# A change to a kernel

A Trainium2 kernel in raw Bass. Each change is traced through the code before it is run; then its result is given, and at the end why.

## The inputs

From the reference program:

~~~python
D_MODEL = 1024
BATCH = 1
SEQ = 128
DEPTH = 2
DEC_BATCH = 1
DEC_SEQ = 256
PAST_LEN = 128
GRID_W = 64
EPS = 1e-6
NEG_BIG = -1e30
ATTN_QBLK = 128
A_HEADS = 4
A_DIM = 32
ROPE_BASE = 10000.0
B_HEADS = 4
B_DK = 64
B_DV = 64
B_CHUNK = 32
C_HEADS = 4
C_DIM = 64
NA_WIN_H = 8
NA_WIN_W = 16
NA_QW = 16
NA_KW = NA_QW + NA_WIN_W
D_GROUPS = 4
D_GROUP_DIM = 64
A_W = A_HEADS * 2 * A_DIM
B_KW = B_HEADS * B_DK
B_VW = B_HEADS * B_DV
C_W = C_HEADS * C_DIM
D_W = D_GROUPS * D_GROUP_DIM
MIX_W = A_W + B_VW + C_W + D_W
PROJ_SPLITS = (A_W, A_W, A_W, B_KW, B_KW, B_KW, B_VW, B_VW, C_W, C_W, C_W, D_W)
PROJ_W = 3 * A_W + 3 * B_KW + 2 * B_VW + 3 * C_W + D_W
N_EXPERTS = 16
N_GROUPS = 4
TOP_K = 2
D_EXPERT = 512
kernel_name = "hybrid_dit_prefix_step"
_drawn_inputs = setup_inputs
def setup_inputs(seed: int = 0) -> dict:
    key = jax.random.key(seed)
    ks = jax.random.split(key, 26)
    f32 = jnp.float32
    nrm = lambda k, shape, s: jax.random.normal(k, shape, f32) * s
    return {
        "x_prompt": nrm(ks[0], (BATCH, SEQ, D_MODEL), 1.0),
        "x_sample": nrm(ks[1], (DEC_BATCH, DEC_SEQ, D_MODEL), 1.0),
        "cache_diff_k": nrm(ks[2], (DEC_BATCH, DEPTH, A_HEADS, PAST_LEN, 2 * A_DIM), 1.0),
        "cache_diff_v": nrm(ks[3], (DEC_BATCH, DEPTH, A_HEADS, PAST_LEN, 2 * A_DIM), 1.0),
        "cache_na_k": nrm(ks[4], (DEC_BATCH, DEPTH, C_HEADS, PAST_LEN, C_DIM), 1.0),
        "cache_na_v": nrm(ks[5], (DEC_BATCH, DEPTH, C_HEADS, PAST_LEN, C_DIM), 1.0),
        "state_hgrn": nrm(ks[6], (DEC_BATCH, DEPTH, 2, B_HEADS, B_DK, B_DV), 0.5),
        "c": nrm(ks[7], (DEC_BATCH, D_MODEL), 1.0),
        "c_ctx": nrm(ks[8], (D_MODEL,), 1.0),
        "norm1_g": 1.0 + nrm(ks[9], (DEPTH, D_MODEL), 0.05),
        "norm2_g": 1.0 + nrm(ks[10], (DEPTH, D_MODEL), 0.05),
        "ada_w": nrm(ks[11], (DEPTH, D_MODEL, 6 * D_MODEL), 0.5 * D_MODEL ** -0.5),
        "ada_b": nrm(ks[12], (DEPTH, 6 * D_MODEL), 0.02),
        "w_in": nrm(ks[13], (DEPTH, D_MODEL, PROJ_W), D_MODEL ** -0.5),
        "w_out": nrm(ks[14], (DEPTH, MIX_W, D_MODEL), MIX_W ** -0.5),
        "diff_lambda": nrm(ks[15], (DEPTH, 4, A_DIM), 0.1),
        "diff_subln_g": 1.0 + nrm(ks[16], (DEPTH, 2 * A_DIM), 0.05),
        "hgrn_lb_logits": nrm(ks[17], (DEPTH, 2, B_KW), 0.5),
        "hgrn_norm_g": 1.0 + nrm(ks[18], (DEPTH, B_DV), 0.05),
        "na_rpb": nrm(ks[19], (DEPTH, C_HEADS, 2 * NA_WIN_H - 1, 2 * NA_WIN_W - 1), 0.5),
        "router_w": nrm(ks[20], (D_MODEL, N_EXPERTS), D_MODEL ** -0.5),
        "router_b": nrm(ks[21], (N_EXPERTS,), 0.01),
        "moe_w_gate": nrm(ks[22], (DEPTH, N_EXPERTS, D_MODEL, D_EXPERT), D_MODEL ** -0.5),
        "moe_w_up": nrm(ks[23], (DEPTH, N_EXPERTS, D_MODEL, D_EXPERT), D_MODEL ** -0.5),
        "moe_w_down": nrm(ks[24], (DEPTH, N_EXPERTS, D_EXPERT, D_MODEL), D_EXPERT ** -0.5),
        "final_norm_g": 1.0 + nrm(ks[25], (D_MODEL,), 0.05),
    }
def setup_inputs(seed=0):
    import zlib
    import numpy as np
    out = dict(_drawn_inputs(seed))
    spreads = {}
    factors = {'state_hgrn': 8.0, 'hgrn_norm_g': 4.049}
    for name, (base, spread) in spreads.items():
        noise = np.random.default_rng([zlib.crc32(name.encode()), seed]).standard_normal(out[name].shape)
        drawn = base * np.exp(spread * noise) if base else spread * noise
        out[name] = __import__('jax').numpy.asarray(drawn.astype(out[name].dtype))
    for name, factor in factors.items():
        out[name] = (out[name] * factor).astype(out[name].dtype)
    return out
~~~

## The kernel

This version passes the check below. Parts that the changes do not touch are left out, as marked.

~~~python
import math
from contextlib import ExitStack
import numpy as np
import concourse.bass as bass
from concourse import mybir
F32 = mybir.dt.float32
U32 = mybir.dt.uint32
ALU = mybir.AluOpType
ACT = mybir.ActivationFunctionType
AX = mybir.AxisListType.X
P = 128
D = 1024
KC = D // P
L = 2
NT = 3
T = NT * P
H = 4
HP = 2
GRID_W = 64
EPS = 1e-6
NE = 16
FE = 512
FC = FE // P
BANKS = 8
SLOTS = 4
# ... lines 26 to 29 left out
DCOLS = 2 * NLEV * P + 4 * P + 2
TINY = 2.0 ** -60
RPB_H, RPB_W = 15, 31
# ... lines 33 to 48 stand in the diff
UNITS = [(t, hp) for t in range(NT) for hp in range(HP)]
ATT = ([("A", 0, h) for h in range(H)] + [("C", 0, h) for h in range(H)]
       + [(m, t, h) for m in "AC" for t in (1, 2) for h in range(H)])
BSLOTS = 2 * len(UNITS)
NSLOT_PROJ = 8
LAST_A = max(i for i, (m, _, _) in enumerate(ATT) if m == "A")
NORM_B, NORM_A = 3, LAST_A + 5
AQ, AK, AV, BV, BG, CV, DU = 0, 256, 512, 768, 1024, 1280, 1536
PTOK = 1792
def filler_jobs(l, at):
# ... lines 59 to 61 left out
    b = BETWEEN[l]
    return ([("row", *b[n])] if n < len(b) else []) + ([("mod", *b[n - 1])] if n else [])
def filler(l, at):
    kind, i = at
    n = i - NSLOT_PROJ if kind == "B" else BSLOTS - NSLOT_PROJ + (i - 1) // 3
# ... lines 67 to 72 stand in the diff
        jobs += [("row", l, j)] + ([("mod", *blocks[n - 1])] if n else [])
    return jobs + [("mod", *blocks[-1])]
def b_jobs(l, n):
    u, h2 = n // 2, n % 2
    jobs = [("kd", l, u)] if h2 == 0 else []
    jobs += [("gram", l, u, h2, g) for g in range(4)] + ([("kv", l, u)] if h2 == 0 else [])
    return jobs + filler_jobs(l, ("B", n))
# ... lines 80 to 95 stand in the diff
        if i < len(ATT):
            jobs += [("sc", l, i, m) for m in range(2 if ATT[i][0] == "A" else 1)]
        if 0 <= i - 2 < len(ATT):
            jobs += [("pT", l, i - 2)]
        if i >= 3:
            jobs += [("ao", l, i - 3)]
# ... lines 102 to 110 stand in the diff
    for l in range(L):
        for job in layer_jobs(l):
# ... lines 113 to 120 left out
def hybrid_step(nc, x_prompt, x_sample, cache_diff_k, cache_diff_v, cache_na_k, cache_na_v, state_hgrn, ada_w, ada_b,
# ... lines 122 to 125 left out
    with ExitStack() as ctx:
# ... lines 127 to 131 left out
        x = sb("x", [P, NT, D])
        hT = sb("hT", [P, KC, T])
        gate = sb("gate", [P, 2, D])
        big = sb("big", [P, 7168])
        dbuf = sb("dbuf", [P, 2 * DCOLS])
        bbuf = sb("bbuf", [P, 3852])
        mprod = sb("mprod", [P, 8, P])
        attT = sb("attT", [P, len(UNITS) * 2, P])
# ... lines 140 to 158 left out
        rtmp = sb("rtmp", [P, 512])
        small = sb("small", [P, 320])
        ps = ctx.enter_context(nc.psum_tensor("ps", [P, BANKS, 512], F32))
        def carve(buf, at, *shape):
            names = "abcde"[:len(shape)]
            v = buf[:, at:at + int(np.prod(shape))]
            if len(shape) == 1:
                return v
            return v.rearrange(f"p ({' '.join(names)}) -> p {' '.join(names)}", **dict(zip(names, shape)))
        def strided(v, offset, *dims):
            return bass.AP(v.tensor, v.offset + offset, [list(v.ap[0])] + [list(d) for d in dims])
        tok = carve(big, 0, NT, PTOK)
        cqT = carve(big, NT * PTOK, HP, T)
        ckT = carve(big, NT * PTOK + HP * T, HP, 4 * P)
        xn = carve(big, 0, NT, D)
        htok = carve(big, 0, NT, D)
        ybuf = carve(big, NT * D, 2, D)
        sS = carve(big, NT * D + 2 * D, FE)
        zb = carve(big, NT * D + 2 * D + FE, FE)
        yr = carve(big, 0, NT, 2, D)
        junk = carve(big, 2 * NT * D, D)
        qT = carve(bbuf, 0, HP, T)
# ... lines 181 to 186 left out
        Z = carve(dbuf, 0, 2, HP, T)
        E = carve(dbuf, 2 * HP * T, 2, HP, T)
        F = carve(dbuf, 4 * HP * T, 2, HP, T)
        dec = [dbuf[:, u * DCOLS:(u + 1) * DCOLS] for u in range(2)]
        prob = carve(dbuf, 0, 2, 2, T)
        wmix = carve(dbuf, 4 * T, 2, T)
        scb = carve(dbuf, 6 * T, 2, T)
        wT = carve(dbuf, 8 * T, 2, T)
        oB = carve(dbuf, 10 * T, NT * H, 64)
        squares = carve(mprod[:, :, :].rearrange("p a b -> p (a b)"), 0, NT * H, 64)
        xg = carve(dbuf, 0, 2, D)
        hTg = carve(dbuf, 2 * D, KC, P)
# ... lines 199 to 209 stand in the diff
            o[0] += int(np.prod(shape))
            return v
# ... lines 212 to 266 left out
        landed = [sem(f"slot{s}_landed") for s in range(SLOTS)]
        d_x, d_const, d_par, d_row, d_out = (sem(n) for n in ("x_landed", "consts_landed", "params_landed", "rows_landed", "outputs_stored"))
        d_st, d_y = sem("scan_states_stored"), sem("y_stored")
# ... lines 270 to 288 left out
        s_rope, s_bias, s_mx, s_pr, s_w = (sem(n) for n in ("rope_done", "bias_masked", "neg_max_ready", "c_latent_probs_ready", "weights_ready"))
# ... lines 290 to 292 left out
        def bank(job, i=0):
            b, nth = place[job]
            return b, nth + i
        def begin(pe, job, i=0):
# ... lines 297 to 300 left out
        def ready(eng, job, i=0):
            b, nth = bank(job, i)
            eng.wait_ge(full[b], nth)
            return ps[:, b, :]
        def moved(eng, job, i=0):
            b, nth = bank(job, i)
            eng.wait_ge(free[b], nth)
        def release(eng, ins, job, i=0):
            b, nth = bank(job, i)
            ins.then_inc(free[b], 1)
            eng.wait_ge(free[b], nth)
        last_job = {}
# ... lines 313 to 319 stand in the diff
        EXPERT_LAST = ["a", "u", "dn1"]
        def exponents(eng, step, l, u):
            t, hp = UNITS[u]
            c2, out = C2[:, hp, t, :], dec[u % 2]
            for n, m in enumerate(LEVELS):
                M, nb = 2 * m, P // (2 * m)
                ref = strided(c2, m, [129, 2], [M, nb], [0, m])
                right, left = (strided(c2, 1 + o_, [P, 2], [M, nb], [1, m]) for o_ in (m, 0))
                step(eng.tensor_tensor(strided(out, n * 2 * P + m, [P, 2], [M, nb], [1, m]), right, ref, ALU.subtract))
                step(eng.tensor_tensor(strided(out, n * 2 * P, [P, 2], [M, nb], [1, m]), ref, left, ALU.subtract))
            at = NLEV * 2 * P
            step(eng.tensor_copy(out[:, at:at + P], c2[:, 1:129]))
            step(eng.tensor_copy(out[:, at + 3 * P:at + 4 * P], c2[:, 129:257]))
            step(eng.tensor_scalar(out[:, at + P:at + 2 * P], c2[:, 129:257], -1.0, c2[:, 257:258], ALU.mult, ALU.add))
            step(eng.tensor_scalar(out[:, at + 2 * P:at + 3 * P], c2[:, 1:129], -1.0, c2[:, 128:129], ALU.mult, ALU.add))
            eng.tensor_copy(out[:, at + 4 * P:at + 4 * P + 2], strided(c2, 128, [129, 2])).then_inc(s_diff, 1)
            eng.wait_ge(s_diff, l * len(UNITS) + u + 1)
# ... lines 337 to 348 left out
        def _(sp):
            sp.dma_start(par[:, :], params).then_inc(d_par, 16)
            for l in range(L):
# ... lines 352 to 372 left out
                def expert_block(e, i, q, first):
                    slot = (len(PRE[l]) + q) % SLOTS
# ... lines 375 to 383 left out
                    sp.dma_start(dst, src).then_inc(landed[slot], 16)
# ... lines 385 to 393 left out
                with sp.If(n_ov > 0):
                    with sp.Fori(0, n_ov) as r:
                        e = sp.value_load(ovt[0:1, bass.ds(r + 1, 1)], min_val=0, max_val=NE - 1)
                        for q, view in enumerate((gview, uview, dview)):
                            dst = ring[:, q, :].rearrange("p (k n) -> p k n", k=(KC, KC, FC)[q])
# ... lines 399 to 407 left out
        def _(pool):
# ... lines 409 to 421 left out
            for l in range(L):
# ... lines 423 to 425 left out
                    pool.dma_start(cachek[:, n, :, :], src[0, l].rearrange("h p d -> p h d")).then_inc(d_cache, 16)
                for hp in range(HP):
# ... lines 428 to 435 stand in the diff
                    pool.wait_ge(d_st, 16 * HP * 2 * l)
                    pool.wait_ge(d_out, 16 * 4 * l)
                qk = tok[:, 1:3, 0:512]
                for t in range(2):
                    v = qk[:, t, :].rearrange("p (g r) -> p g r", r=32)
                    pr = qk[:, t, :].rearrange("p (g r two) -> p g r two", r=16, two=2)
                    rr = rtmp[:, :].rearrange("p (g r two) -> p g r two", r=16, two=2)
                    sn = ropes[:, t, :].unsqueeze(1).broadcast_to([P, 16, 16])
                    step(pool.tensor_tensor(rr[:, :, :, 0], pr[:, :, :, 1], sn, ALU.mult))
                    step(pool.tensor_tensor(rr[:, :, :, 1], pr[:, :, :, 0], sn, ALU.mult))
                    step(pool.tensor_tensor(v, v, ropec[:, t, :].unsqueeze(1).broadcast_to([P, 16, 32]), ALU.mult))
# ... lines 447 to 457 stand in the diff
                    for qt in range(2):
                        for r2 in range(2):
# ... lines 460 to 466 left out
                moved(pool, ("cvdu", l, 0))
                for dst, c0 in ((new_diff_k, AK), (new_diff_v, AV), (new_na_v, CV)):
                    pool.dma_start(dst[0, l].rearrange("h p d -> p h d"),
                                   tok[:, 0, c0:c0 + 256].rearrange("p (h d) -> p h d", h=H)).then_inc(d_out, 16)
# ... lines 471 to 474 left out
                for n in range(HP * 2):
                    hp, d = n // 2, n % 2
                    pool.dma_start(new_state[0, l, d, 2 * hp:2 * hp + 2].rearrange("h k v -> (h k) v"),
                                   stout[:, hp, d, :]).then_inc(d_st, 16)
                for n, o_ in enumerate((oB, oA)):
# ... lines 480 to 490 left out
                    ins = pool.tensor_tensor(o_, o_, gsub[:, 1 - n, l, :].unsqueeze(1).broadcast_to([P, 12, 64]), ALU.mult)
                    if n == 0:
                        step(ins)
                        ob = o_.rearrange("p (t h) c -> p t (h c)", t=NT)
                        ins = pool.tensor_tensor(ob, ob, tok[:, :, BG:BG + 256], ALU.mult)
# ... lines 496 to 523 left out
                with pool.If(n_ov > 0):
                    for b in range(2):
                        pool.wait_ge(d_sc[b], 16 * (NE // 2) * (l + 1))
                    with pool.Fori(0, n_ov) as r:
                        row = pool.value_load(ovt[0:1, bass.ds(r + (1 + MAXOV), 1)], min_val=0, max_val=(NE - 1) * T + 2 * CAP)
                        pool.dma_start(lsto[:, :], table[bass.ds(row, CAP)]).then_inc(o_["list_landed"], 16)
# ... lines 530 to 543 left out
            pool.dma_start(gate[:, 0, :], final_norm_g.partition_broadcast(P)).then_inc(d_fin, 16)
            pool.wait_ge(d_st, 16 * HP * 2 * L)
        @block.scalar
        def _(act):
# ... lines 548 to 568 left out
            def gate_copy(l, which):
                for s in range(2):
# ... lines 571 to 577 stand in the diff
            def modulate(l, which):
                act.wait_ge(s_mod, 2 * l + which + 1)
                for k in range(1, KC, 2):
                    job = ("hT", 2 * l + which, k)
                    p = ready(act, job)
                    for s, (a, b) in enumerate(((0, P), (P, T))):
                        ins = act.activation(hT[:, k, a:b], p[:, a:b], ACT.Identity, scale=A1[:, which, k, s:s + 1],
# ... lines 585 to 587 left out
                    release(act, ins, job)
            def copy_out(dst, job, cols=None, src=None):
                p = ready(act, job)
                release(act, act.activation(dst, p[:, 0:cols] if src is None else src(p), ACT.Copy), job)
# ... lines 592 to 595 left out
            for l in range(L):
                sum_squares(2 * l)
                if l == 0:
                    for n in range(len(ADA_FIRST)):
                        row_copy([(0, j) for j in ADA_FIRST], n)
                modulate(l, 0)
                if l == 0:
# ... lines 603 to 621 stand in the diff
                    act.wait_ge(s_diff, l * len(UNITS) + u + 1)
                    act.activation(dec[u % 2], dec[u % 2], ACT.Exp).then_inc(s_dec, 1)
                def fill_in(at):
                    n = filler(l, at)
                    if n is not None and n < len(BETWEEN[l]):
                        row_copy(BETWEEN[l], n)
                def keys_out(u):
                    copy_out(kdT[:, u % 2, 0:2 if UNITS[u][0] == 0 else 1, :].rearrange("p a b -> p (a b)"), ("kd", l, u),
# ... lines 630 to 655 stand in the diff
                    copy_out(Ud[:, c, 256:768], ("du", l, c, 1), 512)
                for c in range(2):
                    copy_out(hT[:, 6 + c, :], ("dy", l, c), T)
# ... lines 659 to 669 stand in the diff
                                 src=lambda p: p[:, 0:P].rearrange("p (a b) -> p a b", a=HP))
                for hp in range(HP):
                    copy_out(aqT[:, hp, :], ("aT", l, 0, hp), T)
                for hp in range(HP):
                    copy_out(akT[:, hp, :], ("aT", l, 1, hp), 4 * P)
                for i in range(len(ATT) + 3):
                    if i < len(ATT):
# ... lines 677 to 679 left out
                        if i >= 2:
                            ready(act, ("pT", l, i - 2))
# ... lines 682 to 684 left out
                        else:
                            scale = 32 ** -0.5 if m == "A" else 64 ** -0.5
                            for mp in range(2 if m == "A" else 1):
                                p = ready(act, ("sc", l, i, mp))
                                release(act, act.activation(prob[:, i % 2, mp, 0:nk], p[:, 0:nk], ACT.Exp, scale=scale,
                                                            bias=nmx[:, i % 2, mp:mp + 1],
                                                            accum_out=sums[:, i % 2, mp:mp + 1]), ("sc", l, i, mp))
                    if 0 <= i - 2 < len(ATT):
                        nk = T if ATT[i - 2][1] else P
                        copy_out(wT[:, i % 2, 0:nk], ("pT", l, i - 2), nk)
                    if i >= 3:
                        m, t, h = ATT[i - 3]
                        p = ready(act, ("ao", l, i - 3))
                        act.wait_ge(s_w, l * len(ATT) + i - 2)
                        dst = (oA if m == "A" else oC)[:, t * H + h, :]
                        release(act, act.activation(dst, p[:, 0:64], ACT.Copy, scale=rsum[:, (i - 3) % 4, 0:1]), ("ao", l, i - 3))
                    fill_in(("AC", i))
                    if i == NORM_B + 1:
                        rstd_guess(12, 24, s_pss, 2 * l + 1, s_pln)
                    if i == NORM_A + 1:
                        rstd_guess(0, 12, s_pss, 2 * l + 2, s_pln)
# ... lines 706 to 716 stand in the diff
                    moved(act, ("hb", l, t, 0))
# ... lines 718 to 723 stand in the diff
                    release(act, act.activation(dst, p, ACT.Copy), job, e)
                def expert(i, es, first=False, last=False):
# ... lines 726 to 730 left out
                    if not last:
                        p = ready(act, ("a", l), e)
                        release(act, act.activation(sS, p, ACT.Silu), ("a", l), e)
                    if not first:
                        p = ready(act, ("dn0", l), e - 1)
                        stored(act, l, i, es - 1)
                        release(act, act.activation(ybuf[:, (es - 1) % 2, 0:512], p, ACT.Copy, scale=gate_of(e - 1)), ("dn0", l), e - 1)
# ... lines 738 to 746 left out
                with act.If(n_ov > 0):
                    with act.Fori(0, n_ov) as r:
                        act.wait_ge(o_["tensor"], 4 * r + 2)
                        act.activation(sS, ps[:, 2, :], ACT.Silu).then_inc(o_["scalar"], 1)
            sum_squares(2 * L)
        @block.vector
        def _(dve):
# ... lines 754 to 764 left out
            def normalize(n):
                dve.wait_ge(s_ss, n + 1)
                dve.tensor_scalar(ms[:, 0:NT], ss[:, 0:NT], 1.0 / D, EPS, ALU.mult, ALU.add).then_inc(s_ms, 1)
# ... lines 768 to 776 left out
            def modulation(l, j):
                p = ready(dve, ("mod", l, j))
                b = par_ab[:, l, 4 * j:4 * j + 4].unsqueeze(2).broadcast_to([P, 4, 2])
                release(dve, dve.tensor_tensor(modv[:, l, 4 * j:4 * j + 4, :], p[:, 0:8].rearrange("p (c s) -> p c s", s=2), b, ALU.add), ("mod", l, j))
# ... lines 781 to 806 left out
            def operands(l, u):
                t, hp = UNITS[u]
                d_, q0, k0 = dec[u % 2], qT[:, hp, t * P:(t + 1) * P], kT[:, 0, hp, t * P:(t + 1) * P]
                dve.wait_ge(s_dec, l * len(UNITS) + u + 1)
# ... lines 811 to 824 left out
                dve.wait_ge(s_X, l * len(UNITS) + u + 1)
            def masked_scores(l, u, h2):
                dst = attT[:, 2 * u + h2, :]
                for half in range(2):
                    for g in (2 * half, 2 * half + 1):
                        n = min(4, GRAM - 4 * g)
                        p = ready(dve, ("gram", l, u, h2, g))
                        release(dve, dve.tensor_tensor(mprod[:, 4 * (g % 2):4 * (g % 2) + n, :],
                                                       p[:, 0:n * P].rearrange("p (a b) -> p a b", a=n),
                                                       mk[:, 4 * g:4 * g + n, :], ALU.mult), ("gram", l, u, h2, g))
# ... lines 835 to 841 left out
                dve.wait_ge(s_att, (l * len(UNITS) + u) * 2 + h2 + 1)
            def states(l, u):
# ... lines 844 to 852 stand in the diff
                    if t == 0:
                        ins = dve.tensor_copy(stout[r, hp, :, :], p[r, 0:2 * P].rearrange("p (d c) -> p d c", d=2)[:, :, 64 * h2:64 * h2 + 64])
                    else:
                        ins = dve.scalar_tensor_tensor(out=S1[r, hp, t - 1, :], in0=S0[r, hp, t - 1, :],
# ... lines 857 to 860 left out
                release(dve, ins, job)
# ... lines 862 to 868 left out
            for l in range(L):
                normalize(2 * l)
                if l == 0:
                    for j in ADA_FIRST:
                        modulation(0, j)
# ... lines 874 to 914 left out
                def fill_in(at):
                    n = filler(l, at)
                    if n:
                        modulation(*BETWEEN[l][n - 1])
# ... lines 919 to 932 left out
                for i in range(len(ATT) + 3):
# ... lines 934 to 974 left out
                    fill_in(("AC", i))
# ... lines 976 to 985 left out
                for c in range(0, 6, 2):
                    p = ready(dve, ("mT", l, c))
                    release(dve, dve.tensor_copy(hT[:, c, :], p[:, 0:T]), ("mT", l, c))
                gate_diagonals(l, 0)
                for s in range(2):
                    for b in range(2):
                        moved(dve, ("gbc", l, 0, s, b))
                for t in range(NT):
                    for b in range(2):
                        job = ("wo", l, b, t)
                        p = ready(dve, job)
                        release(dve, dve.tensor_tensor(mflat[:, 0:512], p, gate[:, min(t, 1), b * 512:(b + 1) * 512], ALU.mult), job)
                        xs = x[:, t, b * 512:(b + 1) * 512]
                        ins = dve.tensor_tensor(xs, xs, mflat[:, 0:512], ALU.add)
# ... lines 1000 to 1003 left out
                gate_diagonals(l, 1)
# ... lines 1005 to 1014 stand in the diff
                dve.wait_ge(s_re, l + 1)
# ... lines 1016 to 1043 left out
                p = ready(dve, ("pos", l))
                step(dve.tensor_tensor(posn, p[:, 0:NT * NE].rearrange("p (t e) -> p t e", t=NT),
                                       erow.unsqueeze(1).broadcast_to([P, NT, NE]), ALU.add))
                release(dve, dve.tensor_copy(cnt, p[:, NT * NE:(NT + 1) * NE]), ("pos", l))
                payf = pay[:, :, :, :].bitcast(F32)
                tmp3 = slotc.rearrange("p (t g) e -> p t (g e)", g=4)
                for k in range(2):
                    step(dve.tensor_tensor(tmp3, picks[k], posn, ALU.mult))
                    step(dve.tensor_reduce(slotf[:, :, k:k + 1], tmp3, AX, ALU.add))
# ... lines 1053 to 1058 stand in the diff
                step(dve.tensor_tensor_scan(pin, ones[:, 0:NE], novv, 0.0, ALU.mult, ALU.add))
# ... lines 1060 to 1079 left out
                def expert(i, es, first=False, last=False):
                    e = i * EXP_PER_BODY + es
                    if not last:
                        p = ready(dve, ("xt0", l), e)
                        release(dve, dve.tensor_copy(hTg[:, 0:4, :].rearrange("p a b -> p (a b)"), p), ("xt0", l), e)
                    if not first:
                        p = ready(dve, ("dn1", l), e - 1)
                        stored(dve, l, i, es - 1)
                        release(dve, dve.tensor_scalar(ybuf[:, (es - 1) % 2, 512:1024], p, gate_of(e - 1), None, ALU.mult), ("dn1", l), e - 1)
# ... lines 1089 to 1114 left out
                for s in range(2):
                    for b in range(2):
                        moved(dve, ("gbc", l, 1, s, b))
                for t in range(NT):
# ... lines 1119 to 1121 left out
                    step(dve.tensor_tensor(y, y, gate[:, min(t, 1), :], ALU.mult))
# ... lines 1123 to 1126 left out
            dve.tensor_tensor(xn, xn, gate[:, 0, :].unsqueeze(1).broadcast_to([P, NT, D]), ALU.mult).then_inc(s_y, 1)
        @block.tensor
        def _(pe):
            def slot(l, kind, j):
                n = BLOCK_NO[(kind, l, j)]
                pe.wait_ge(landed[n % SLOTS], 16 * (n // SLOTS + 1))
                return ring[:, n % SLOTS, :].rearrange("p (k n) -> p k n", k=KC)
# ... lines 1134 to 1139 left out
            def mod_rows(l, j):
                w, job = slot(l, "ada", j), ("row", l, j)
                p = begin(pe, job)
                for k in range(KC):
# ... lines 1144 to 1150 stand in the diff
                for c in range(4):
                    ins = pe.matmul(p[:, 2 * c:2 * c + 2], rows[:, b, c * P:(c + 1) * P], fold, start=True, stop=True)
                fill(ins, job)
            def gate_spread(l, which):
                for n in range(4):
                    job = ("gbc", l, which, n // 2, n % 2)
# ... lines 1157 to 1164 left out
            def hidden(n):
                pe.wait_ge(s_xn, n + 1)
                for k in range(KC):
                    transposes(("hT", n, k), [xn[:, t, k * P:(k + 1) * P] for t in range(NT)])
                for k in range(KC):
                    moved(pe, ("hT", n, k))
            def by_token(l, w, job, t, c0, c1):
                p = begin(pe, job)
                fill(matmuls(p[:, 0:c1 - c0], [(hT[:, k, t * P:(t + 1) * P], w[:, k, c0:c1]) for k in range(KC)]), job)
            def by_feature(l, w, job, c):
                p = begin(pe, job)
                fill(matmuls(p[:, 0:T], [(w[:, k, c * P:(c + 1) * P], hT[:, k, :]) for k in range(KC)]), job)
            pe.wait_ge(s_sc, 1)
            for l in range(L):
# ... lines 1179 to 1187 left out
                def fill_in(at):
                    n = filler(l, at)
                    if n is not None and n < len(BETWEEN[l]):
                        mod_rows(*BETWEEN[l][n])
                    if n:
                        mod_turn(*BETWEEN[l][n - 1], (n - 1) % 2)
                def b_products(n):
                    u, h2 = n // 2, n % 2
                    t, hp = UNITS[u]
                    d_, at = dec[u % 2], NLEV * 2 * P
                    dirs = (0, 1) if t == 0 else (t - 1,)
                    if n == 0:
                        for tt in range(NT):
                            moved(pe, ("bvg", l, tt))
                    if h2 == 0:
                        pe.wait_ge(s_X, l * len(UNITS) + u + 1)
                        transposes(("kd", l, u), [d_[:, at + (2 + d) * P:at + (3 + d) * P] for d in dirs])
                    r = slice(64 * h2, 64 * h2 + 64)
                    for g in range(4):
                        job = ("gram", l, u, h2, g)
                        p = begin(pe, job)
                        for k in range(4 * g, min(4 * g + 4, GRAM)):
                            if k < 2 * NLEV:
                                a = b = d_[r, k * P:(k + 1) * P]
                            else:
                                a, b = d_[r, at:at + P], qT[r, hp, t * P:(t + 1) * P]
                            ins = pe.matmul(p[:, (k % 4) * P:(k % 4 + 1) * P], a, b, start=True, stop=True)
                        fill(ins, job)
                    if h2 == 0:
                        job = ("kv", l, u)
                        p = begin(pe, job)
                        moved(pe, ("kd", l, u))
                        for k in range(len(dirs)):
                            ins = pe.matmul(p[:, k * P:(k + 1) * P], kdT[:, u % 2, k, :], tok[:, t, BV + hp * P:BV + (hp + 1) * P],
# ... lines 1222 to 1258 stand in the diff
                for c in range(2):
                    ch = slice(DU + c * P, DU + (c + 1) * P)
                    p = begin(pe, ("du", l, c, 0))
                    fill(pe.matmul(p[:, 0:256], tok[:, 0, ch], dftc, start=True, stop=True), ("du", l, c, 0))
                    p = begin(pe, ("du", l, c, 1))
                    fill(matmuls(p, [(tok[:, 1 + t, ch], dftl[:, t, :]) for t in range(2)]), ("du", l, c, 1))
# ... lines 1265 to 1271 left out
                pe.wait_ge(d_cache, 64 * (l + 1))
                transposes(("cc", l), [cachek[:, 2, 2 * hp:2 * hp + 2, :].rearrange("p a b -> p (a b)") for hp in range(HP)])
# ... lines 1274 to 1281 stand in the diff
                for t in range(NT):
                    for h2 in range(2):
# ... lines 1284 to 1286 left out
                        for hp in range(HP):
                            h = 2 * hp + h2
                            pairs = [(attT[:, 2 * (t * HP + hp) + h2, :], tok[:, t, BV + 64 * h:BV + 64 * h + 64])]
# ... lines 1290 to 1293 left out
                pe.wait_ge(s_rope, l + 1)
                for hp in range(HP):
                    transposes(("aT", l, 0, hp), [tok[:, t, AQ + hp * P:AQ + (hp + 1) * P] for t in range(NT)])
                for hp in range(HP):
                    kc = cachek[:, 0, 2 * hp:2 * hp + 2, :].rearrange("p a b -> p (a b)")
                    kt = [tok[:, t, AK + hp * P:AK + (hp + 1) * P] for t in range(NT)]
# ... lines 1300 to 1304 left out
                for hp in range(HP):
                    moved(pe, ("cq", l, hp))
                for i in range(len(ATT) + 3):
# ... lines 1308 to 1328 left out
                    if i >= 3:
                        m, t, h = ATT[i - 3]
                        c0 = AV if m == "A" else CV
# ... lines 1332 to 1335 left out
                        vt = [tok[:, tt, c0 + 64 * h:c0 + 64 * h + 64] for tt in range(NT)]
                        v = [cachek[:, 1 if m == "A" else 3, h, :], vt[1], vt[2]] if t else [vt[0]]
                        fill(matmuls(p[:, 0:64], [(w_[:, n * P:(n + 1) * P], v[n]) for n in range(len(v))]), job)
                    fill_in(("AC", i))
# ... lines 1340 to 1349 left out
                    moved(pe, ("dy", l, c))
                gate_spread(l, 0)
# ... lines 1352 to 1359 stand in the diff
                job = ("rt", l)
                p = begin(pe, job)
                pe.wait_ge(d_row, 16 * 5)
# ... lines 1363 to 1374 stand in the diff
                    def block_of(c, q):
                        n = n0 + 3 * c + q
                        pe.wait_ge(landed[n % SLOTS], i * (16 * 3 * EXP_PER_BODY // SLOTS) + 16 * (n // SLOTS + 1))
                        return ring[:, n % SLOTS, :].rearrange("p (k n) -> p k n", k=(KC, KC, FC)[q])
# ... lines 1379 to 1388 left out
                    if not first:
                        moved(pe, ("u", l), e - 1)
                        turn("zt", e - 1, [zb[:, f * P:(f + 1) * P] for f in range(FC)])
# ... lines 1392 to 1397 left out
                    if not first:
                        w = block_of(es - 1, 2)
                        moved(pe, ("zt", l), e - 1)
                        for b in range(2):
                            p = begin(pe, (f"dn{b}", l), e - 1)
                            fill(matmuls(p, [(zTg[:, f, :], w[:, f, b * 512:(b + 1) * 512]) for f in range(FC)]), (f"dn{b}", l), e - 1)
# ... lines 1404 to 1439 left out
def constants():
# ... lines 1441 to 1451 left out
    pos = np.arange(2 * P)
# ... lines 1453 to 1466 left out
def slot_words():
    empty = np.tile(np.array([0, NOWHERE, 0, 0], np.uint32), (P, NE * T // P))
    tok, k = np.arange(T), np.arange(2)
# ... lines 1470 to 1511 left out
~~~

## The check

Each version is built for the chip and then run in the instruction-level simulator with its race detector on. The run must end, and the outputs must be finite and agree with the reference within bounds. A version can fail by a data race, a semaphore race, a deadlock, NaN or inf, wrong values, a read of memory that it has not written, or a refusal by the build. The simulator fills memory that was never written with NaN and refuses most reads of bytes that still belong to an earlier tile.

## Change 1, to the kernel above

~~~diff
--- before.py
+++ after.py
@@ -33,16 +33,17 @@
 RPER = 2 * GRID_W - 1
 ADA_FIRST = [0, 1, 2, 3]
 ADA_REST = list(range(4, 12))
-WIN_ORDER = [1, 2, 3, 0, 4, 5]
+WIN_ORDER = [2, 1, 3, 0, 4, 5]
 EXP_PER_BODY = 4
 CAP = P
 MAXOV = 5
 NOWHERE = 1 << 20
 EJOBS = ["xt0", "xt1", "zt", "a", "dn0", "dn1", "u"]
 NBODY = NE // EXP_PER_BODY
-BETWEEN = [[(l, j) for j in ADA_REST] + [(l + 1, j) for j in ADA_FIRST if l + 1 < L] for l in range(L)]
+BETWEEN = [[(l, j) for j in ADA_REST] for l in range(L)]
+AHEAD = [[(l + 1, j) for j in ADA_FIRST if l + 1 < L] for l in range(L)]
 PRE = [[("ada", 0, j) for j in ADA_FIRST if l == 0] + [("win", l, j) for j in WIN_ORDER]
-       + [("ada", m, j) for m, j in BETWEEN[l]] + [("wout", l, j) for j in range(2)] for l in range(L)]
+       + [("ada", m, j) for m, j in BETWEEN[l]] + [("wout", l, j) for j in range(2)] + [("ada", m, j) for m, j in AHEAD[l]] for l in range(L)]
 FIRST_BLOCK = [sum(len(PRE[m]) + 3 * NE for m in range(l)) for l in range(L)]
 BLOCK_NO = {blk: FIRST_BLOCK[l] + n for l in range(L) for n, blk in enumerate(PRE[l])}
 assert all(len(p) % SLOTS == 0 for p in PRE) and 3 * NE % SLOTS == 0 and 3 * EXP_PER_BODY % SLOTS == 0
@@ -67,6 +68,9 @@
     if n < 0 or n > len(BETWEEN[l]) or (kind == "AC" and i % 3 != 1):
         return None
     return n
+def ahead_jobs(l, n):
+    b = AHEAD[l]
+    return ([("row", *b[n])] if n < len(b) else []) + ([("mod", *b[n - 1])] if 0 < n <= len(b) else [])
 def pipelined(blocks):
     jobs = []
     for n, (l, j) in enumerate(blocks):
@@ -80,16 +84,15 @@
 def layer_jobs(l):
     jobs = pipelined([(0, j) for j in ADA_FIRST]) if l == 0 else []
     jobs += [("hT", 2 * l, k) for k in range(KC)]
+    jobs += [("z", l, d, hp) for d in range(2) for hp in range(HP)]
     jobs += [("bq", l, 0), ("bq", l, 1)] + [("av", l, t) for t in range(NT)]
-    jobs += [("z", l, d, hp) for d in range(2) for hp in range(HP)]
-    jobs += [("bvg", l, t) for t in range(NT)] + [("aqk", l, t) for t in range(NT)]
-    jobs += b_jobs(l, 0) + b_jobs(l, 1) + [("cq", l, hp) for hp in range(HP)]
-    jobs += b_jobs(l, 2) + b_jobs(l, 3) + [("ck", l, hp) for hp in range(HP)] + b_jobs(l, 4) + b_jobs(l, 5)
-    jobs += [("cvdu", l, 0), ("cvdu", l, 1)] + b_jobs(l, 6) + b_jobs(l, 7) + [("cvdu", l, 2)]
+    jobs += [("bvg", l, t) for t in range(NT)] + [("aqk", l, 0)] + b_jobs(l, 0) + b_jobs(l, 1)
+    jobs += [("aqk", l, 1), ("aqk", l, 2)] + b_jobs(l, 2) + b_jobs(l, 3) + [("cq", l, hp) for hp in range(HP)]
+    jobs += b_jobs(l, 4) + b_jobs(l, 5) + [("ck", l, hp) for hp in range(HP)] + b_jobs(l, 6) + b_jobs(l, 7)
+    jobs += [("cvdu", l, 0), ("cvdu", l, 1)] + b_jobs(l, 8) + b_jobs(l, 9) + [("cvdu", l, 2)]
     jobs += [("du", l, c, w) for c in range(2) for w in range(2)] + [("dy", l, c) for c in range(2)]
     jobs += [("cc", l), ("nk", l)]
-    for n in range(NSLOT_PROJ, BSLOTS):
-        jobs += b_jobs(l, n)
+    jobs += b_jobs(l, 10) + b_jobs(l, 11)
     jobs += [("bo", l, t, h2) for t in range(NT) for h2 in range(2)]
     jobs += [("aT", l, w, hp) for w in range(2) for hp in range(HP)]
     for i in range(len(ATT) + 3):
@@ -102,9 +105,10 @@
         jobs += filler_jobs(l, ("AC", i))
     jobs += [("mT", l, c) for c in range(6)] + [("gbc", l, 0, s, b) for s in range(2) for b in range(2)]
     jobs += [("wo", l, b, t) for t in range(NT) for b in range(2)]
-    jobs += [("gbc", l, 1, s, b) for s in range(2) for b in range(2)]
-    jobs += [("hT", 2 * l + 1, k) for k in range(KC)] + [("hb", l, t, b) for t in range(NT) for b in range(2)]
-    jobs += [("rt", l), ("pos", l)]
+    gbc = [("gbc", l, 1, s, b) for s in range(2) for b in range(2)]
+    hb = [("hb", l, t, b) for t in range(NT) for b in range(2)]
+    jobs += ahead_jobs(l, 0) + gbc + ahead_jobs(l, 1) + [("hT", 2 * l + 1, k) for k in range(KC)]
+    jobs += ahead_jobs(l, 2) + hb + [("rt", l)] + ahead_jobs(l, 3) + [("pos", l)] + ahead_jobs(l, 4)
     return jobs
 def place_jobs():
     place, n, uses = {}, 0, [0] * BANKS
@@ -199,11 +203,12 @@
         zTg = carve(dbuf, 2 * D + KC * P, FC, P)
         mflat = mprod[:, :, :].rearrange("p a b -> p (a b)")
         diag = carve(mflat, 0, 2, 4, P)
+        rows2 = carve(dbuf, 2 * D + KC * P + FC * P, 2, 512)
         rows = gate[:, 0, :].rearrange("p (b n) -> p b n", b=2)
         lamt = carve(mflat, 0, L, 4, 32)
         Ud = carve(hT[:, :, :].rearrange("p a b -> p (a b)"), 0, 2, 768)
         nkout = carve(rtmp, 0, H, 64)
-        stout = carve(rtmp, 256, HP, 2, 64)
+        stout = carve(gate[:, 1, :], 0, HP, 2, 64)
         o = [0]
         def cst(*shape):
             v = carve(const, o[0], *shape)
@@ -313,7 +318,7 @@
         for l in range(L):
             for j in ADA_FIRST + ADA_REST:
                 last_job[("ada", l, j)] = ("row", l, j)
-            for j, job in zip(WIN_ORDER, [("av", l, 2), ("z", l, 1, 1), ("bvg", l, 2), ("aqk", l, 2), ("ck", l, 1), ("cvdu", l, 2)]):
+            for j, job in zip(WIN_ORDER, [("z", l, 1, 1), ("av", l, 2), ("bvg", l, 2), ("aqk", l, 2), ("ck", l, 1), ("cvdu", l, 2)]):
                 last_job[("win", l, j)] = job
             for j in range(2):
                 last_job[("wout", l, j)] = ("wo", l, j, NT - 1)
@@ -428,8 +433,13 @@
                     for d in range(2):
                         pool.dma_start(S0[:, hp, d, :], state_hgrn[0, l, d, 2 * hp:2 * hp + 2].rearrange("h k v -> (h k) v")).then_inc(d_state, 16)
                 if l == 0:
-                    ready(pool, ("z", 0, 1, 1))
+                    ready(pool, ("av", 0, 2))
                     pool.dma_start(skew, rpb_pad.unsqueeze(1).broadcast_to([L * H * RPB_H, GRID_W, RPER])).then_inc(d_skew, 16)
+                def later_exponents(u):
+                    ready(pool, ("gram", l, u - 2, 1, 3))
+                    exponents(pool, step, l, u)
+                later_exponents(2)
+                later_exponents(3)
                 for t in range(NT):
                     moved(pool, ("aqk", l, t))
                 if l:
@@ -447,11 +457,8 @@
                     step(pool.tensor_tensor(pr[:, :, :, 0], pr[:, :, :, 0], rr[:, :, :, 0], ALU.subtract))
                     step(pool.tensor_tensor(pr[:, :, :, 1], pr[:, :, :, 1], rr[:, :, :, 1], ALU.add))
                 pool.engine_nop().then_inc(s_rope, 1)
-                def later_exponents(u):
-                    ready(pool, ("gram", l, u - 2, 1, 3))
-                    exponents(pool, step, l, u)
-                for u in range(2, len(UNITS)):
-                    later_exponents(u)
+                later_exponents(4)
+                later_exponents(5)
                 if l == 0:
                     pool.wait_ge(d_skew, 16)
                 for h in range(H):
@@ -571,7 +578,7 @@
                     for b in range(2):
                         p = ready(act, ("gbc", l, which, s, b))
                         release(act, act.activation(gate[:, s, b * 512:(b + 1) * 512], p, ACT.Copy), ("gbc", l, which, s, b))
-            def row_copy(blocks, n):
+            def row_copy(blocks, n, rows=rows):
                 if n >= 2:
                     ready(act, ("mod", *blocks[n - 2]))
                 copy_out(rows[:, n % 2, :], ("row", *blocks[n]), 512)
@@ -603,19 +610,15 @@
                     act.wait_ge(s_lbl, 1)
                     act.activation(lbe, lbe, ACT.Exp).then_inc(s_lbe, 1)
                     act.activation(lme, lm2, ACT.Exp).then_inc(s_lbe, 1)
-                for hp in range(HP):
-                    p = ready(act, ("bq", l, hp))
-                    release(act, act.activation(qT[:, hp, :], p[:, 0:T], ACT.Silu), ("bq", l, hp))
-                for t in range(NT):
-                    copy_out(tok[:, t, AV:AV + 256], ("av", l, t), 256)
                 for d in range(2):
                     for hp in range(HP):
                         moved(act, ("z", l, d, hp))
                 act.activation(E, Z, ACT.Exp, scale=-1.0).then_inc(s_e, 1)
-                for t in range(NT):
-                    p = ready(act, ("bvg", l, t))
-                    act.activation(tok[:, t, BV:BV + 256], p[:, 0:256], ACT.Copy)
-                    release(act, act.activation(tok[:, t, BG:BG + 256], p[:, 256:512], ACT.Silu), ("bvg", l, t))
+                for hp in range(HP):
+                    p = ready(act, ("bq", l, hp))
+                    release(act, act.activation(qT[:, hp, :], p[:, 0:T], ACT.Silu), ("bq", l, hp))
+                for t in range(NT):
+                    copy_out(tok[:, t, AV:AV + 256], ("av", l, t), 256)
                 act.wait_ge(s_f, l + 1)
                 act.activation(F, F, ACT.Ln).then_inc(s_lf, 1)
                 def decays(u):
@@ -630,26 +633,37 @@
                              (2 if UNITS[u][0] == 0 else 1) * P)
                 def by_tokens(job, c0, t):
                     copy_out(tok[:, t, c0:c0 + 512], (job, l, t), 512)
+                def values_out(t):
+                    p = ready(act, ("bvg", l, t))
+                    act.activation(tok[:, t, BV:BV + 256], p[:, 0:256], ACT.Copy)
+                    release(act, act.activation(tok[:, t, BG:BG + 256], p[:, 256:512], ACT.Silu), ("bvg", l, t))
+                values_out(0)
+                values_out(1)
+                decays(0)
+                values_out(2)
+                decays(1)
                 by_tokens("aqk", 0, 0)
+                keys_out(0)
                 by_tokens("aqk", 0, 1)
-                decays(0)
                 by_tokens("aqk", 0, 2)
-                keys_out(0)
-                decays(1)
+                decays(2)
+                keys_out(1)
                 for hp in range(HP):
                     copy_out(cqT[:, hp, :], ("cq", l, hp), T)
-                decays(2)
-                keys_out(1)
+                decays(3)
+                keys_out(2)
                 for hp in range(HP):
                     p = ready(act, ("ck", l, hp))
                     step(act.activation(ckT[:, hp, 0:P], p[:, 0:P], ACT.Copy))
                     release(act, act.activation(ckT[:, hp, 2 * P:4 * P], p[:, P:T], ACT.Copy), ("ck", l, hp))
-                decays(3)
-                keys_out(2)
+                decays(4)
+                keys_out(3)
                 by_tokens("cvdu", CV, 0)
                 by_tokens("cvdu", CV, 1)
-                decays(4)
-                keys_out(3)
+                decays(5)
+                keys_out(4)
+                fill_in(("B", 8))
+                fill_in(("B", 9))
                 by_tokens("cvdu", CV, 2)
                 for c in range(2):
                     copy_out(Ud[:, c, 0:256], ("du", l, c, 0), 256)
@@ -659,11 +673,9 @@
                 copy_out(ckT[:, :, P:2 * P], ("cc", l), src=lambda p: p[:, 0:256].rearrange("p (a b) -> p a b", a=HP))
                 act.wait_ge(s_rope, l + 1)
                 copy_out(rtmp[:, 0:256], ("nk", l), 256)
-                decays(5)
-                for u in range(NSLOT_PROJ // 2, len(UNITS)):
-                    keys_out(u)
-                    fill_in(("B", 2 * u))
-                    fill_in(("B", 2 * u + 1))
+                keys_out(5)
+                fill_in(("B", 10))
+                fill_in(("B", 11))
                 for t in range(NT):
                     for h2 in range(2):
                         copy_out(oB[:, t * H + h2:(t + 1) * H:2, :], ("bo", l, t, h2),
@@ -706,11 +718,18 @@
                 for c in range(1, 6, 2):
                     copy_out(hT[:, c, :], ("mT", l, c), T)
                 ready(act, ("mod", *BETWEEN[l][-1]))
+                act.wait_ge(d_st, 16 * HP * 2 * (l + 1))
                 gate_copy(l, 0)
                 act.wait_ge(d_out, 16 * 4 * (l + 1))
                 sum_squares(2 * l + 1)
+                def row_ahead(n):
+                    if n < len(AHEAD[l]):
+                        row_copy(AHEAD[l], n, rows2)
+                row_ahead(0)
                 gate_copy(l, 1)
+                row_ahead(1)
                 modulate(l, 1)
+                row_ahead(2)
                 for t in range(NT):
                     copy_out(htok[:, t, 512:], ("hb", l, t, 1))
                 for t in range(NT):
@@ -718,6 +737,7 @@
                 act.dma_start(hrow.rearrange("(t p) d -> p t d", p=P), htok).then_inc(d_hrow, 16)
                 act.wait_ge(s_rl, l + 1)
                 act.activation(score, logit, ACT.Exp, scale=-1.0).then_inc(s_re, 1)
+                row_ahead(3)
                 act.wait_ge(d_lst, 16 * (l + 1))
                 def copy(dst, job, e):
                     p = ready(act, job, e)
@@ -844,9 +864,7 @@
                 t, hp = UNITS[u]
                 job = ("kv", l, u)
                 p = ready(dve, job)
-                if t == 0:
-                    dve.wait_ge(s_rope, l + 1)
-                else:
+                if t:
                     dve.wait_ge(d_state, 16 * 4 * (l + 1))
                 for h2 in range(2):
                     r = slice(64 * h2, 64 * h2 + 64)
@@ -1005,10 +1023,14 @@
                 scales(l, 1)
                 dve.wait_ge(d_out, 16 * 4 * (l + 1))
                 normalize(2 * l + 1)
+                if AHEAD[l]:
+                    modulation(*AHEAD[l][0])
                 modulate(l, 1)
                 for t in range(NT):
                     p = ready(dve, ("hb", l, t, 0))
                     release(dve, dve.tensor_copy(htok[:, t, 0:512], p), ("hb", l, t, 0))
+                if AHEAD[l]:
+                    modulation(*AHEAD[l][1])
                 p = ready(dve, ("rt", l))
                 release(dve, dve.tensor_copy(logit, p[:, 0:NT * NE].rearrange("p (t e) -> p t e", t=NT)), ("rt", l))
                 dve.engine_nop().then_inc(s_rl, 1)
@@ -1053,6 +1075,8 @@
                     step(dve.tensor_tensor(tmp3, picks[k], gates, ALU.mult))
                     step(dve.tensor_reduce(payf[:, :, k, 2:3], tmp3, AX, ALU.add))
                 dve.tensor_copy(slotu[:, :, :], slotf).then_inc(s_pay, 1)
+                for blk in AHEAD[l][2:]:
+                    modulation(*blk)
                 step(dve.tensor_scalar(novv, cnt, float(CAP), None, ALU.is_gt))
                 step(dve.tensor_scalar(ex2, cnt, float(2 * CAP), None, ALU.is_gt))
                 step(dve.tensor_tensor(novv, novv, ex2, ALU.add))
@@ -1144,7 +1168,7 @@
                     c = 32 * (k % 4)
                     ins = pe.matmul(p[c:c + 32, :], scp[:, k, :], w[:, k, :], start=(k < 4), stop=(k >= 4), tile_position=(0, c))
                 fill(ins, job)
-            def mod_turn(l, j, b):
+            def mod_turn(l, j, b, rows=rows):
                 job = ("mod", l, j)
                 p = begin(pe, job)
                 moved(pe, ("row", l, j))
@@ -1222,37 +1246,40 @@
                                             start=True, stop=True)
                         fill(ins, job)
                     fill_in(("B", n))
-                w = slot(l, "win", 1)
-                for hp in range(HP):
-                    by_feature(l, w, ("bq", l, hp), 2 + hp)
-                for t in range(NT):
-                    by_token(l, w, ("av", l, t), t, 0, 256)
                 w = slot(l, "win", 2)
                 for d in range(2):
                     for hp in range(HP):
                         by_feature(l, w, ("z", l, d, hp), 2 * d + hp)
+                w = slot(l, "win", 1)
+                for hp in range(HP):
+                    by_feature(l, w, ("bq", l, hp), 2 + hp)
+                for t in range(NT):
+                    by_token(l, w, ("av", l, t), t, 0, 256)
                 w = slot(l, "win", 3)
                 for t in range(NT):
                     by_token(l, w, ("bvg", l, t), t, 0, 512)
                 w = slot(l, "win", 0)
-                for t in range(NT):
-                    by_token(l, w, ("aqk", l, t), t, 0, 512)
+                by_token(l, w, ("aqk", l, 0), 0, 0, 512)
                 b_products(0)
                 b_products(1)
+                for t in (1, 2):
+                    by_token(l, w, ("aqk", l, t), t, 0, 512)
+                b_products(2)
+                b_products(3)
                 w = slot(l, "win", 4)
                 for hp in range(HP):
                     by_feature(l, w, ("cq", l, hp), hp)
-                b_products(2)
-                b_products(3)
+                b_products(4)
+                b_products(5)
                 for hp in range(HP):
                     by_feature(l, w, ("ck", l, hp), 2 + hp)
-                b_products(4)
-                b_products(5)
+                b_products(6)
+                b_products(7)
                 w = slot(l, "win", 5)
                 for t in (0, 1):
                     by_token(l, w, ("cvdu", l, t), t, 0, 512)
-                b_products(6)
-                b_products(7)
+                b_products(8)
+                b_products(9)
                 by_token(l, w, ("cvdu", l, 2), 2, 0, 512)
                 for t in range(NT):
                     moved(pe, ("cvdu", l, t))
@@ -1274,8 +1301,8 @@
                 for hp in range(HP):
                     moved(pe, ("ck", l, hp))
                 transposes(("nk", l), [ckT[:, hp, 0:P] for hp in range(HP)])
-                for n in range(NSLOT_PROJ, BSLOTS):
-                    b_products(n)
+                b_products(10)
+                b_products(11)
                 for u in range(len(UNITS)):
                     moved(pe, ("kv", l, u))
                 pe.wait_ge(s_att, 2 * len(UNITS) * (l + 1))
@@ -1352,8 +1379,17 @@
                 for t in range(NT):
                     for b in range(2):
                         by_token(l, slot(l, "wout", b), ("wo", l, b, t), t, 0, 512)
+                def ahead(n):
+                    b = AHEAD[l]
+                    if n < len(b):
+                        mod_rows(*b[n])
+                    if 0 < n <= len(b):
+                        mod_turn(*b[n - 1], (n - 1) % 2, rows2)
+                ahead(0)
                 gate_spread(l, 1)
+                ahead(1)
                 hidden(2 * l + 1)
+                ahead(2)
                 for t in range(NT):
                     for b in range(2):
                         transposes(("hb", l, t, b), [hT[:, k, t * P:(t + 1) * P] for k in range(4 * b, 4 * b + 4)])
@@ -1363,12 +1399,14 @@
                 for t in range(NT):
                     ins = matmuls(p[:, t * NE:(t + 1) * NE], [(hT[:, k, t * P:(t + 1) * P], wrt[:, k, :]) for k in range(KC)])
                 fill(ins, job)
+                ahead(3)
                 job = ("pos", l)
                 p = begin(pe, job)
                 pe.wait_ge(s_sel, l + 1)
                 for t in range(NT):
                     matmuls(p[:, t * NE:(t + 1) * NE], [(ones, selm[:, b, :]) for b in range(t)] + [(tri, selm[:, t, :])])
                 fill(matmuls(p[:, NT * NE:(NT + 1) * NE], [(ones, selm[:, b, :]) for b in range(NT)]), job)
+                ahead(4)
                 n0 = FIRST_BLOCK[l] + len(PRE[l])
                 def expert(i, es, first=False, last=False):
                     e = i * EXP_PER_BODY + es
~~~

### Trace

**1. Hunks in order.**
- Constants: `WIN_ORDER` leads with block 2. `BETWEEN[0]` shrinks from 12 to 8 entries. `AHEAD` holds layer 1's first four ada blocks, now after `wout` in `PRE`.
- `ahead_jobs` is new.
- `layer_jobs`: z moves before bq/av, the b jobs start earlier, and the ahead jobs sit around gbc/hT/hb/rt/pos (PSUM banks).
- Carves: `rows2` in `dbuf`; `stout` moves from `rtmp` to `gate[:, 1, :]`.
- `last_job`: zip follows the new `WIN_ORDER`.
- Pool: skew waits on av; exponents 2 and 3 go before rope, 4 and 5 after.
- Scalar: `row_copy` gets a buffer argument; E before bq/av; new copy order; `d_st` wait; `row_ahead`.
- Vector: the `s_rope` wait in `states` is gone; `modulation` of AHEAD at three places.
- Tensor: `mod_turn` buffer argument, new product order, `ahead(n)`.

**2. Ring blocks.** `PRE[0]` is 4+6+8+2+4 = 24 blocks and `PRE[1]` 6+8+2 = 16; both divide by 4, so the assert holds. In layer 0: win 2,1,3,0,4,5 are blocks 4 to 9, ada 4..11 are 10 to 17, wout 18 and 19, ada(1,0..3) 20 to 23. The zip gives win 2 → z(1,1), win 1 → av 2, win 3 → bvg 2, win 0 → aqk 2, matching the last user of each in the tensor program.

Could a block be needed before its slot can empty? Filler B8 reads block 10 (slot 2), which replaces block 6, last used by bvg 2. B9 reads block 11, replacing block 7, last used by aqk 2, issued before `b_products(2)`. Block 9 stays in slot 1 until cvdu 2; block 13, its successor, is wanted at B11, after cvdu 2. Blocks 22 and 23 replace wout 0 and 1, both finished before `ahead(0)`. No cycle. The release tests for the first expert blocks are left out.

**3. Job order against tensor order.** The program is z, bq, av, bvg, aqk 0, b0, b1, aqk 1 and 2, b2, b3, cq, b4, b5, ck, b6, b7, cvdu 0 and 1, b8, b9, cvdu 2, du, dy, cc, nk, b10, b11. `layer_jobs` lists the same. `w = slot(l, "win", 0)` still serves aqk 1 and 2: `b_products` has its own locals. Fillers: n = i − 8 at B8..B11 gives 0..3, and AC gives n = 4 + (i−1)//3, so n = 8 comes at i = 13, the last `mod`; larger n return None. All `BETWEEN` blocks are consumed.

**4. Projection-phase waits.** The placement body is left out; rotation over eight banks is taken for the hand run. From z as 0: bq 4–5, av 6–8, bvg 9–11, aqk 0 is 12, kd0 13, gram(0,0) 14–17, kv0 18, gram(0,1) 19–22, aqk 1 and 2 are 23–24.

Does scalar stall before it frees a bank that the tensor engine needs? It waits for z moved (vector), then writes E, bq, av, waits `s_f`, runs Ln, then bvg 0, bvg 1, `decays(0)`, bvg 2, `decays(1)`, aqk 0, kd0. `decays(0)` and `decays(1)` need `s_diff` counts 1 and 2 from vector, which need Ln's output and the scan. kv0 waits for kd0, which comes after `decays(1)`. Exponents 1 therefore must not sit behind `states(0)` on vector. That line is left out; pool's count 3 for u = 2 already depends on vector having issued 1 and 2 first.

Middle trip: `decays(2)` needs pool's u = 2, released by gram(0,1,3) in b1; `keys_out(1)` serves b2. `decays(3)` needs b3, already before cq; then `keys_out(2)` serves kv in b4. Scalar does reach kd2 without waiting for ck. Last trip: `decays(5)` needs gram(3,1,3) in b7, before cvdu 0 and 1, then kd4 for b8, rows at B8 and B9, then cvdu 2. kd5 follows nk, as on tensor. No cycle.

**5. Exponents on pool before rope.** Question: is `dec[0]` overwritten while u = 0 is in use? `ready(pool, ("gram", l, u - 2, 1, 3))` follows the last gram matmul reading it, and that matmul follows `s_X`, vector's read of `dec`. The kd transposes were issued earlier on tensor, whose matmuls the Trainium skill's TensorE page states complete in program order. The same wait guards u = 3, 4 and 5. Exponents 4 now wait behind rope, which needs aqk 0..2 moved; scalar moves them before `decays(2)`. Closed.

**6. `stout` in `gate[:, 1, :]`.** Size HP·2·64 = 256 of 1024 columns. `rows` is `gate[:, 0, :]`, disjoint. In layer 0 vector writes it and pool's DMA reads it. Scalar then overwrites with `gate_copy(l, 0)` only after `act.wait_ge(d_st, 16 * HP * 2 * (l + 1))`: 64 at l = 0, 128 at l = 1, exactly four DMAs of 16 each. In layer 1 vector writes again after its own stepped `y*gate` product of layer 0, and after the gbc moves, which follow the 64 wait. The removed `s_rope` wait protected `rtmp`; nothing of `stout` lies there now, and `nkout` still waits `s_rope`. Pool's wait ahead of its DMA is left out, but its producer is unchanged.

**7. `rows2`.** Offset 2048+1024+512 = 3584, length 1024, end 4608. With `NLEV` = 7 (consistent with four gram groups) `dbuf` holds 2·2306 = 4612. It shares 3584–3839 with `wT` and 3840–4607 with `oB`. Is either live? The first write is `row_ahead(0)` after job row(1,0), which tensor issues after wo, hence after the ao matmuls and mT transposes that read them. `xg`, `hTg` and `zTg` end at 3584. Reuse of half n % 2 waits `ready(act, ("mod", *blocks[n - 2]))`. Layer 1's Z comes after all four mods. Closed.

**8. The ahead chain.** Call row0 a: gbc a+1..4, row1 a+5, mod0 a+6, hT a+7..14, row2 a+15, mod1 a+16, hb a+17..22, rt a+23, row3 a+24, mod2 a+25, pos a+26, mod3 a+27.
- hT 7 reuses mod0's bank: vector runs `modulation(*AHEAD[l][0])` before `modulate(l, 1)`. hT 6 reuses row1's bank, freed by `row_ahead(1)` before scalar's `modulate`.
- rt reuses row2's bank: freed by `row_ahead(2)`.
- row3 reuses mod1's: vector frees it after its hb copies, before waiting for rt.
- mod3 needs row3 moved: scalar does it after Exp, which needs rt, already issued. pos needs `s_sel`, independent of mod3. Vector takes mod2 and mod3 after `s_pay`; scalar's `d_lst` wait comes after `row_ahead(3)`.

For l = 1 `AHEAD` is empty: `ahead(0)` fails n < 0, and 0 < n <= 0 never holds. mod_turn reads `rows2` half (n−1) % 2, the half the copy wrote.

**9. Values for layer 1.** `modv` rows for layer 1 blocks 0..3 are written by vector in layer 0, before vector's layer 1 `scales` and its `s_mod` increment. Matmul operands keep their shapes and SBUF placement, so legality does not change. Moving E ahead of bq: `qT` is read in `operands` after `s_dec`, which scalar increments after `release` of bq waited on its own completion. Closed.

**10. Weighing.** No fault is found. The riskiest access is `stout` inside `gate[:, 1, :]`, closed by scalar's `d_st` wait; next the `decays(1)`-before-kd0 order, resting on vector's hidden but constrained sequence. The forecast is a pass, with residual doubt in the left-out vector and placement lines.

Verdict before the run: it passes the check (chance of passing: 82 in 100).

### Result

The version passed the check.

## Why change 1 passed

A near version deadlocked:

~~~text
DeadlockException: Deadlock detected!
simulate(): machine quiescent with 20 timeline(s) still parked — deadlock:
  core 0 I-1525: parked on SemWait { wait: SyncWait { sync_type: semaphore, id: 101, ant_name: Some("bank1_filled"), wait_mode: sem_ge_imm, wait_value: Some(6), wait_reg: None }, receive_overhead_ns: 8 }
  core 0 I-3375: parked on SemWait { wait: SyncWait { sync_type: semaphore, id: 183, ant_name: Some("rope_done"), wait_mode: sem_ge_imm, wait_value: Some(1), wait_reg: None }, receive_overhead_ns: 7 }
[cut]
~~~

From that version to this one:

~~~diff
--- before.py
+++ after.py
@@ -209,5 +209,5 @@
         Ud = carve(hT[:, :, :].rearrange("p a b -> p (a b)"), 0, 2, 768)
         nkout = carve(rtmp, 0, H, 64)
-        stout = carve(rtmp, 256, HP, 2, 64)
+        stout = carve(gate[:, 1, :], 0, HP, 2, 64)
         o = [0]
         def cst(*shape):
@@ -719,4 +719,5 @@
                     copy_out(hT[:, c, :], ("mT", l, c), T)
                 ready(act, ("mod", *BETWEEN[l][-1]))
+                act.wait_ge(d_st, 16 * HP * 2 * (l + 1))
                 gate_copy(l, 0)
                 act.wait_ge(d_out, 16 * 4 * (l + 1))
@@ -864,7 +865,5 @@
                 job = ("kv", l, u)
                 p = ready(dve, job)
-                if t == 0:
-                    dve.wait_ge(s_rope, l + 1)
-                else:
+                if t:
                     dve.wait_ge(d_state, 16 * 4 * (l + 1))
                 for h2 in range(2):
~~~

The risk is the Pool reorder. `later_exponents(2)` and `later_exponents(3)` now stand before the rope, and `later_exponents(3)` waits for the last gram of unit 1. The near version kept `dve.wait_ge(s_rope, l + 1)` in `states` for t == 0, because `stout` lay in `rtmp`, which the rope uses as scratch. Unit 0 has t = 0, so vector parks there before it releases the kv bank, and its remaining work for the B units does not follow. The tensor engine then cannot reach unit 1's last gram, Pool cannot reach the rope, and `rope_done` stays at 0.

The message shows a wait for `rope_done` to reach 1, which is likely vector's. It does not name the engine behind the `bank1_filled` wait for 6.

The passing version moves `stout` to `gate[:, 1, :]`, so `states` keeps only `if t:` with the `d_state` wait. The new sharing is closed by `act.wait_ge(d_st, 16 * HP * 2 * (l + 1))`: 64 in layer 0 and 128 in layer 1, before `gate_copy(l, 0)` overwrites those columns. The Trainium skill's DMA page says data has landed only once the full increment has arrived; four stores of 16 give 64 per layer. Dropping that wait alone is not run.

On a chip. No chip run of this version is shown, and a pass in the simulator leaves that open.

The trace in hindsight. Step 6 decided the memory side: `stout` in `gate[:, 1, :]` and the `d_st` count of 64, then 128. It reads the removed wait only as one that "protected `rtmp`", which is true. Neither it nor step 5 saw that keeping the wait closes a cycle with the moved exponents, so the reason the removal was needed is missing.

Step 9 is wrong in one detail: it says matmul operands keep their SBUF placement, but `mod_turn` now reads the `AHEAD` blocks from `rows2` in `dbuf` instead of `gate`. Their shapes and partitions are the same, so its conclusion stands. Step 4 rested on a guessed eight-bank rotation and on vector's left-out order, step 7 on NLEV = 7 inferred, and step 2 left the first expert blocks open. The pass settles those doubts for this simulated run only.

To carry over. When work that waits on later products is moved ahead of a semaphore's increment, check every wait on that semaphore for an engine those products need. If such a wait is dropped by moving its buffer, check that the buffer's new place has its own wait before the next overwrite.
